# A change to a kernel

A Trainium2 kernel in raw Bass. Each change is traced through the code before it is run; then its result is given, and at the end why.

## The inputs

From the reference program:

~~~python
D_MODEL = 2048
BATCH = 1
SEQ = 128
DEPTH = 1
DEC_BATCH = 1
DEC_SEQ = 512
PAST_LEN = 128
GRID_W = 64
RW_HEADS = 16
RW_HEAD = 64
RW_DIM = RW_HEADS * RW_HEAD
DECAY_LORA = 64
AAA_LORA = 64
GATE_LORA = 128
RW_LN_EPS = 64e-5
HG_HEADS = 8
HG_DK = 128
HG_DV = 128
HG_KDIM = HG_HEADS * HG_DK
HG_VDIM = HG_HEADS * HG_DV
HG_CHUNK = 32
N_EXPERTS = 16
EXPERT_FF = 1024
CAPACITY_FACTOR = 2
NORM_EPS = 1e-6
N_MOD = 6
RW_COLS = 3 * RW_DIM + 2 * DECAY_LORA + 2 * AAA_LORA + GATE_LORA
HG_COLS = 3 * HG_KDIM + 2 * HG_VDIM
GATE_COLS = 2 * D_MODEL
IN_COLS = RW_COLS + HG_COLS + GATE_COLS
kernel_name = 'hybrid_rwkv7_hgrn2_ecmoe_diffusion_step'
_drawn_inputs = setup_inputs
def setup_inputs(seed: int = 0) -> dict:
    key = jax.random.key(seed)
    ks = iter(jax.random.split(key, 32))
    nrm = lambda shape, scale: jax.random.normal(next(ks), shape, jnp.float32) * scale
    uni = lambda shape, lo, hi: jax.random.uniform(next(ks), shape, jnp.float32, lo, hi)
    D = D_MODEL
    return {
        'x_prompt': nrm((BATCH, SEQ, D), 1.0),
        'x_sample': nrm((DEC_BATCH, DEC_SEQ, D), 1.0),
        'c': nrm((DEC_BATCH, D), 1.0),
        'state_rwkv': nrm((DEC_BATCH, DEPTH, 2, RW_HEADS, RW_HEAD, RW_HEAD), 0.5),
        'state_hgrn': nrm((DEC_BATCH, DEPTH, 2, HG_HEADS, HG_DK, HG_DV), 0.5),
        'c_ctx': nrm((D,), 1.0),
        'norm1_g': 1.0 + nrm((DEPTH, D), 0.02),
        'norm2_g': 1.0 + nrm((DEPTH, D), 0.02),
        'final_norm_g': 1.0 + nrm((D,), 0.02),
        'ada_w': nrm((DEPTH, D, N_MOD * D), D ** -0.5),
        'ada_b': nrm((DEPTH, N_MOD * D), 0.02),
        'w_in': nrm((DEPTH, D, IN_COLS), D ** -0.5),
        'rw_mu': uni((DEPTH, 2, RW_COLS), 0.0, 0.5),
        'rw_w0': uni((DEPTH, 2, RW_DIM), -5.0, 1.0),
        'rw_w2': nrm((DEPTH, 2, DECAY_LORA, RW_DIM), 0.5 * DECAY_LORA ** -0.5),
        'rw_a0': nrm((DEPTH, 2, RW_DIM), 0.5),
        'rw_a2': nrm((DEPTH, 2, AAA_LORA, RW_DIM), 0.5 * AAA_LORA ** -0.5),
        'rw_g2': nrm((DEPTH, GATE_LORA, RW_DIM), GATE_LORA ** -0.5),
        'rw_k_k': 0.85 + nrm((DEPTH, RW_DIM), 0.05),
        'rw_k_a': 1.0 + nrm((DEPTH, RW_DIM), 0.05),
        'rw_r_k': nrm((DEPTH, RW_HEADS, RW_HEAD), 0.1),
        'rw_ln_w': 1.0 + nrm((DEPTH, RW_DIM), 0.05),
        'rw_ln_b': nrm((DEPTH, RW_DIM), 0.02),
        'hg_lb': nrm((DEPTH + 1, 2, HG_KDIM), 1.0),
        'hg_norm_g': 1.0 + nrm((DEPTH, HG_VDIM), 0.02),
        'w_br_rwkv': nrm((DEPTH, RW_DIM, D), RW_DIM ** -0.5),
        'w_br_hgrn': nrm((DEPTH, HG_VDIM, D), HG_VDIM ** -0.5),
        'w_out': nrm((DEPTH, D, D), D ** -0.5),
        'moe_router': nrm((DEPTH, D, N_EXPERTS), D ** -0.5),
        'moe_w_gate': nrm((DEPTH, N_EXPERTS, D, EXPERT_FF), D ** -0.5),
        'moe_w_up': nrm((DEPTH, N_EXPERTS, D, EXPERT_FF), D ** -0.5),
        'moe_w_down': nrm((DEPTH, N_EXPERTS, EXPERT_FF, D), EXPERT_FF ** -0.5),
    }
def setup_inputs(seed=0):
    import zlib
    import numpy as np
    out = dict(_drawn_inputs(seed))
    spreads = {}
    factors = {'state_rwkv': 16.63,
     'state_hgrn': 8.0,
     'norm1_g': 2.673,
     'norm2_g': 3.02,
     'final_norm_g': 8.193,
     'rw_ln_w': 3.312,
     'rw_ln_b': 17.669,
     'hg_norm_g': 5.307}
    for name, (base, spread) in spreads.items():
        noise = np.random.default_rng([zlib.crc32(name.encode()), seed]).standard_normal(out[name].shape)
        drawn = base * np.exp(spread * noise) if base else spread * noise
        out[name] = jnp.asarray(drawn.astype(out[name].dtype))
    for name, factor in factors.items():
        out[name] = (out[name] * factor).astype(out[name].dtype)
    return out
~~~

## The kernel

This version passes the check below. Parts that the changes do not touch are left out, as marked.

~~~python
from contextlib import ExitStack, contextmanager
import math
import concourse.bass as bass
from concourse import mybir
P = 128
D = 2048
KT = D // P
NS, NP = 512, 128
T = NS + NP
TT = T // P
GRID_W = 64
RW_HEADS, RW_DIM = 16, 1024
PAIRS = RW_HEADS // 2
L = 64
NCH = T // L
BL = L // 2
HG_HEADS = 8
# ... lines 18 to 31 left out
AX_X = mybir.AxisListType.X
# ... lines 33 to 37 left out
    before = nc.snapshot_sems()
# ... lines 39 to 46 left out
def stage_modulation(nc, I, S):
    with ExitStack() as ctx:
# ... lines 49 to 58 left out
        part = [sb(f"part{i}", [P, 512]) for i in range(2)]
        cond, pick = S["cond"], S["pick"]
        ps = ctx.enter_context(nc.psum_tensor("psA", [P, 8, 512], F32))
# ... lines 62 to 108 left out
        def _(pool):
            C = S["consts"]
# ... lines 111 to 133 left out
        def _(pe):
# ... lines 135 to 154 left out
            def fold(n):
# ... lines 156 to 158 left out
                for c in range(4):
                    at = 8 * (n % 2) + 2 * c
                    mm = nc.tensor.matmul(ps[:, 3, at:at + 2], part[n % 2][:, c * P:(c + 1) * P], pick[:, :], start=True, stop=True)
# ... lines 162 to 178 left out
        def _(act):
            act.wait_ge(s_ptab, 3)
            nc.scalar.activation(th[:, :], S["ptab"][:, 0, C_S:C_S + 2 * KT], ACT.Tanh, scale=0.5).then_inc(s_th, 1)
            def copy(n):
# ... lines 183 to 185 left out
                nc.scalar.activation(part[n % 2][:, :], ps[:, n % BANKS, :], ACT.Copy).then_inc(s_part, 1)
# ... lines 187 to 194 left out
            nc.scalar.activation(std[:, :], ssq[:, :], ACT.Sqrt, scale=1.0 / D, bias=S["consts"]["eps"][:, 0:1]).then_inc(s_std, 1)
# ... lines 196 to 198 left out
        def _(dve):
# ... lines 200 to 218 left out
            for i in range(4):
                js = slice(4 * i, 4 * i + 4)
                dve.wait_ge(s_mod, 2 * i + 2)
                for m in range(2):
                    c = KT * m + 4 * i
                    ins = nc.vector.tensor_tensor(modT[:, c:c + 4, :], ps[:, 3, 8 * m:8 * m + 8].rearrange("p (n s) -> p n s", s=2),
# ... lines 225 to 246 left out
def make_masks(nc, pool, s_m, C):
# ... lines 248 to 271 left out
    link(nc.gpsimd.memset(C["ci"][:, :], 0.0))
    for h in range(2):
        link(nc.gpsimd.affine_select(out=C["ci"][L * h:L * h + L, :], in_=C["ci"][L * h:L * h + L, :],
# ... lines 275 to 295 left out
def stage_lora(nc, I, S):
    with ExitStack() as ctx:
# ... lines 298 to 302 left out
        ps = ctx.enter_context(nc.psum_tensor("psL", [P, 8, 512], F32))
# ... lines 304 to 325 left out
        def _(act):
            for i in range(3):
                act.wait_ge(s_p, i + 1)
                nc.scalar.activation(as_halves(raw[:, i, :]), half_view(ps, 2 * i), ACT.Copy).then_inc(s_raw, 1)
            act.wait_ge(s_mix, 1)
            nc.scalar.activation(lora[:, 0, :], lora[:, 0, :], ACT.Tanh).then_inc(s_th, 1)
            nc.scalar.activation(lora[:, 2, :], lora[:, 2, :], ACT.Tanh, scale=0.5).then_inc(s_th, 1)
# ... lines 333 to 349 left out
def stage_rwkv(nc, I, O, S):
    with ExitStack() as ctx:
        sb = lambda name, shape, dt=F32: ctx.enter_context(nc.sbuf_tensor(name, shape, dt))
        C = S["consts"]
        sems = {}
        def sem(name):
            if name not in sems:
                sems[name] = nc.alloc_semaphore("rw_" + name)
            return sems[name]
# ... lines 359 to 362 left out
        t1, t2, t3, t4, t5 = (sb(f"t{i}", [P, T]) for i in range(1, 6))
        lor = sb("lorasum", [P, 2, 2, T])
        gate = [sb(f"gate{i}", [P, T]) for i in range(2)]
        t6, t7, t8 = (raw[:, i, :] for i in range(3))
        pp, dp, tot = sb("pp", [P, 15]), sb("dp", [P, 9]), sb("tot", [P, NCH])
        both = range(2)
        KR, BK = ([sb(f"{n}{d}", [P, NCH, 2, L]) for d in both] for n in ("KR", "BK"))
        Bc, Kc, Ak, Rb, Rk = ([sb(f"{n}{d}", [P, NCH, L]) for d in both] for n in ("Bc", "Kc", "Ak", "Rb", "Rk"))
        X = [sb(f"X{d}", [P, NCH, 3, L]) for d in both]
        etot = [sb(f"etot{d}", [P, NCH]) for d in both]
        Sc = [sb(f"Sc{d}", [P, 2, L]) for d in both]
        Ec, nR, cSA = ([sb(f"{n}{d}", [P, L]) for d in both] for n in ("Ec", "nR", "cSA"))
        Vn = sb("Vn", [P, NCH, L])
        s0 = sout = sb("s0", [P, 2, L])
        ps = ctx.enter_context(nc.psum_tensor("psR", [P, 8, 512], F32))
        block = ctx.enter_context(nc.Block())
        g2, lora, ci = [S["lw"][:, i] for i in range(2)], S["lora"], C["ci"]
        blockones = C["bd"][:, 0].rearrange("p g l -> p (g l)")
        def cols(b, n, width, at=0):
            return ps[:, b, at:at + n * width].rearrange("p (c l) -> p c l", l=width)
        order = [[c if c < 8 else c for c in range(NCH)], [7 - j for j in range(8)] + [9, 8]]
        HALVES = ((0, 5), (5, 5))
        UNITS, LEV = len(HALVES), 5
        quarter = [slice(BL * i, BL * i + BL) for i in range(4)]
        column = [slice(BL * (i % 2), BL * (i % 2) + BL) for i in range(4)]
        near = [[2 * h + d for h in range(2)] for d in both]
        far = near[::-1]
        flat = lambda d, c: X[d][:, c].rearrange("p m l -> p (m l)")
        YT = X[0][:, :, 1, :].rearrange("p c (g l) -> p c g l", g=2)
        INV = 2 * UNITS * (LEV - 1)
        def tile_source(n):
            if n < 3:
                return n * RW_DIM
            r, i = divmod(n - 3, 7)
            return GATE0 + (4 * r + i) * P if i < 4 else (i - 4) * RW_DIM + (r + 1) * P
# ... lines 398 to 403 stand in the diff
        def _(sp):
            win = I["w_in"][0].rearrange("(k p) n -> p k n", p=P)
            for n in range(3, TILES):
                sp.wait_ge(sem("tile_done"), n - SLOTS + 1)
                c = tile_source(n)
                sp.dma_start(w[n % SLOTS][:, :, :], win[:, :, c:c + P]).then_inc(S["rw_in"][n % SLOTS], 16)
                if n >= 8 and (n - 8) % 7 == 0 and (n - 8) // 7 + 1 < PAIRS:
                    r = (n - 8) // 7 + 1
                    if r >= 2:
                        sp.wait_ge(sem("gate_sums"), r - 1)
                        sp.wait_ge(sem("lora_sums"), 2 * r - 2)
                    lora_weights(sp, I, S, r)
            for i in (2, 0, 1):
                n = TILES + (i - TILES) % SLOTS
                sp.wait_ge(sem("tile_done"), n - SLOTS + 1)
                c = HG0 + i * HG_DIM
                sp.dma_start(w[i][:, :, :], win[:, :, c:c + P]).then_inc(S["hg_in"][i], 16)
        @block.gpsimd
        def _(pool):
            for r in range(PAIRS):
                if r:
                    pool.wait_ge(sem("final_out"), 32 * r)
                for d in both:
                    pool.dma_start(s0[:, d, :], I["state_rwkv"][0, 0, d].rearrange("h v k -> (h v) k")[r * P:(r + 1) * P, :])\
                        .then_inc(sem("s0_in"), 16)
                def store_gate(i):
                    pool.wait_ge(sem("tile_taken"), first_gate(r) + i + 1)
                    pool.dma_start(S["gates"][4 * r + i], gate[i % 2][:, :]).then_inc(sem(f"gate_out{i % 2}"), 16)
                for i in range(2):
                    store_gate(i)
                for d in both:
                    for g, (c0, n) in enumerate(GROUPS):
                        pool.wait_ge(sem("m_ready"), (2 * r + d) * 3 + g + 1)
                        for q, at in zip(quarter, column):
                            nc.gpsimd.tensor_tensor(X[d][q, c0:c0 + n, 2, 0:BL], X[d][q, c0:c0 + n, 1, at], bcast(ci[q, at], n, 1), ALU.add)\
# ... lines 439 to 442 left out
                for d in both:
                    for i, (q, at) in enumerate(zip(quarter, column)):
                        nc.gpsimd.tensor_copy(X[d][q, :, 0, at], X[d][q, :, 2, 0:BL]).then_inc(sem("tt_placed"), 1)
                    for i in far[d]:
                        nc.gpsimd.memset(X[d][quarter[i], :, 0, BL * d:BL * d + BL], 0.0).then_inc(sem("tt_placed"), 1)
# ... lines 448 to 458 left out
        def _(pe):
            W = lambda name, n: pe.wait_ge(sem(name), n)
            done = [0]
            def fill(count):
                for p in range(done[0], min(done[0] + count, TILES * TILE)):
                    n, i = divmod(p, TILE)
                    h, k = divmod(i, KT)
                    if i == 0:
                        pe.wait_ge(S["rw_in"][n % SLOTS], 16 * (n // SLOTS + 1))
                        if n >= 2:
                            W("tile_taken", n - 1)
# ... lines 470 to 478 left out
            def heads(out, lhsT, rhs, start=True, stop=True, part=False):
                for h in range(2):
                    q = slice(L * h, L * h + L)
                    mm = nc.tensor.matmul(out[q], lhsT[q], rhs[q], start=start, stop=stop, skip_group_check=part)
                return mm
            def grams(r, d):
                for g, (c0, n) in enumerate(GROUPS):
# ... lines 486 to 488 left out
                    for c in range(c0, c0 + n):
                        mm = heads(cols(4, n, P)[:, c - c0, :], Bc[d][:, c, :], KR[d][:, c].rearrange("p g l -> p (g l)"))
# ... lines 491 to 493 left out
                    for c in range(c0, c0 + n):
                        mm = heads(cols(5, n, P)[:, c - c0, :], Kc[d][:, c, :], KR[d][:, c].rearrange("p g l -> p (g l)"))
# ... lines 496 to 498 left out
                    for c in range(c0, c0 + n):
                        mm = heads(cols(6, n, L)[:, c - c0, :], KR[d][:, c, 0, :], Bc[d][:, c, :])
# ... lines 501 to 503 left out
                    for c in range(c0, c0 + n):
                        heads(cols(7, n, P)[:, c - c0, 0:L], Bc[d][:, c, :], ci)
                        mm = heads(cols(7, n, P)[:, c - c0, L:P], Kc[d][:, c, :], ci)
# ... lines 507 to 511 left out
            def inverse(r):
# ... lines 513 to 518 left out
                for i in range(LEV):
                    for d in both:
                        for k, (c0, n) in enumerate(HALVES):
# ... lines 522 to 526 left out
                            for c in range(c0, c0 + n):
                                o = cols(4 + q % 4, n, 3 * BL)[:, c - c0, :]
                                if i == 0:
                                    N = lambda j: X[d][quarter[j], c, 0, column[j]]
                                    M = lambda j: X[d][quarter[j], c, 1, column[j]]
                                    blocks(o[:, 0:BL], M, N)
                                    mm = blocks(o[:, BL:L], N, M)
                                    continue
                                N = lambda j: X[d][quarter[j], c, 1, 0:BL]
                                M = lambda j: X[d][quarter[j], c, 1, BL:L]
                                if i < LEV - 1:
                                    blocks(o[:, 0:BL], M, N)
                                if i < LEV - 2:
                                    mm = blocks(o[:, BL:3 * BL], N, lambda j: flat(d, c)[quarter[j], 3 * BL:5 * BL])
                                else:
                                    mm = blocks(o[:, L:3 * BL], N, lambda j: X[d][quarter[j], c, 2, 0:BL])
                            mm.then_inc(sem("inv_sums"), 1)
                            fill(4)
                fill(5)
                W("inv_copied", INV * (r + 1))
                W("inv_added", INV * (r + 1))
                for k, (c0, n) in enumerate(HALVES):
                    y, t = cols(4 + 2 * k, n, BL), cols(5 + 2 * k, n, BL)
                    for c in range(c0, c0 + n):
                        for d in both:
                            for i, j in zip(near[d], far[d]):
                                nc.tensor.matmul(y[quarter[i], c - c0, :], X[d][quarter[j], c, 0, BL * d:BL * d + BL],
                                                 X[d][quarter[j], c, 2, 0:BL], start=True, stop=True)
                        for d in both:
                            for i in near[d]:
                                mm = nc.tensor.matmul(t[quarter[i], c - c0, :], X[d][quarter[i], c, 2, 0:BL], ci[quarter[i], column[i]],
                                                      start=True, stop=True)
                    mm.then_inc(sem("far_sums"), 1)
                fill(5)
                W("far_taken", UNITS * (r + 1))
                for c in range(NCH):
                    mm = blocks(cols(6, NCH, BL)[:, c, :], lambda j: YT[quarter[j], c, 1, :], lambda j: YT[quarter[j], c, 0, :])
                mm.then_inc(sem("corner"), 1)
            def scan(r):
# ... lines 566 to 589 stand in the diff
                        if hs:
# ... lines 591 to 605 stand in the diff
                if r:
                    W("round_done", r)
                    W("ln_root", r)
                for step in both:
                    if step:
                        W("lora_taken", 4 * r + 2)
                    for h in range(2):
                        for m in range(2):
                            q = slice(L * (m ^ step), L * (m ^ step) + L)
                            mm = nc.tensor.matmul(ps[:, 4 + 2 * m + h, 0:HALF], g2[r % 2][q, m, :], lora[q, m, h * HALF:(h + 1) * HALF],
                                                  start=True, stop=True)
                    mm.then_inc(sem("lora_sums"), 1)
                    fill(8)
                W("lora_taken", 4 * r + 4)
                W("kk_squares", r + 1)
                sums(blockones, t3[:, :], 4).then_inc(sem("kk_sums"), 1)
                W("mixed", 3 * r + 3)
                for c in range(NCH):
                    mm = heads(ps[:, 6 + c // 8, (c % 8) * L:(c % 8 + 1) * L], mix[:, 2, c * L:(c + 1) * L], ci)
                mm.then_inc(sem("v_turned"), 1)
                fill(76)
                W("v_taken", r + 1)
                W("kk_max", r + 1)
                for d in both:
                    for k in range(1, 5):
                        W("factors", 8 * r + 4 * d + k) if k == 4 else None
                    grams(r, d)
                inverse(r)
                fill(4)
                scan(r)
                fill(10)
                W("final_taken", 2 * r + 2)
                W("bonus_products", r + 1)
                sums(blockones, t1[:, :], 4).then_inc(sem("bonus_sums"), 1)
                W("y_taken", 2 * r + 2)
# ... lines 641 to 647 left out
                fill(first_gate(r + 1) * TILE - done[0])
        @block.scalar
        def _(act):
            W = lambda name, n: act.wait_ge(sem(name), n)
            A = nc.scalar.activation
            def take_raw(n, i, r):
# ... lines 654 to 656 left out
                A(as_halves(raw[:, i, :]), half_view(ps, 2 * (n % 2)), ACT.Copy).then_inc(sem("tile_taken"), 1)
            def take_gate(r, i):
                n, k = first_gate(r) + i, 2 * r + i // 2
# ... lines 660 to 662 left out
                A(as_halves(gate[i % 2][:, :]), half_view(ps, 2 * (n % 2)), ACT.Tanh, scale=0.5).then_inc(sem("tile_taken"), 1)
            for i in range(3):
                take_raw(i, i, 0)
            for r in range(PAIRS):
                last = r == PAIRS - 1
                W("derived", r + 1)
                for step in both:
                    W("lora_sums", 2 * r + step + 1)
                    for m in range(2):
                        d = m ^ step
                        A(as_halves(lor[:, d, m, :]), half_view(ps, 4 + 2 * m), ACT.Tanh, scale=0.5, bias=dp[:, 3 + 2 * m + d:4 + 2 * m + d])\
                            .then_inc(sem("lora_taken"), 1)
                W("kk_raw", r + 1)
                A(t3[:, :], kk[:, :], ACT.Square).then_inc(sem("kk_squares"), 1)
                W("v_turned", r + 1)
                A(Vn[:, :, :].rearrange("p c l -> p (c l)"), ps[:, 6:8, :].rearrange("p a n -> p (a n)")[:, 0:T], ACT.Copy).then_inc(sem("v_taken"), 1)
                W("kk_max", r + 1)
                A(t4[:, :], t4[:, :], ACT.Sqrt).then_inc(sem("kk_root"), 1)
                for d in both:
                    W("logs", 2 * r + d + 1)
                    A(etot[d][:, :], tot[:, :], ACT.Exp).then_inc(sem("exps"), 1)
                    A(t6, t5[:, :], ACT.Exp).then_inc(sem("exps"), 1)
                    A(t7, t4[:, :], ACT.Exp).then_inc(sem("exps"), 1)
                    A(t8, t4[:, :], ACT.Exp, scale=-1.0).then_inc(sem("exps"), 1)
                    take_gate(r, d)
                for d in both:
                    for g, (c0, n) in enumerate(GROUPS):
                        W("bk_turned", (2 * r + d) * 3 + g + 1)
                        A(BK[d][:, c0:c0 + n].rearrange("p c g l -> p (c g l)"), ps[:, 7, 0:n * P], ACT.Copy).then_inc(sem("bk_taken"), 1)
                for i in range(LEV - 1):
                    for d in both:
                        for k, (c0, n) in enumerate(HALVES):
                            q = (i * 2 + d) * UNITS + k
                            w = L if i < LEV - 2 else BL
                            if q == 2:
                                take_gate(r, 2)
                            if q == 11:
                                take_gate(r, 3)
                            W("inv_sums", 2 * UNITS * LEV * r + q + 1)
                            A(X[d][:, c0:c0 + n, 1, 0:w], cols(4 + q % 4, n, 3 * BL)[:, :, 0:w], ACT.Copy).then_inc(sem("inv_copied"), 1)
                if not last:
                    take_raw(first_gate(r) + 4, 0, r + 1)
                for k, (c0, n) in enumerate(HALVES):
                    W("far_sums", UNITS * r + k + 1)
                    A(YT[:, c0:c0 + n], ps[:, 4 + 2 * k:6 + 2 * k, 0:n * BL].rearrange("p g (c l) -> p c g l", c=n), ACT.Copy)\
                        .then_inc(sem("far_taken"), 1)
# ... lines 709 to 715 stand in the diff
                if not last:
                    take_raw(first_gate(r) + 5, 1, r + 1)
                W("y_centred", r + 1)
                A(t2[:, :], t4[:, :], ACT.Square).then_inc(sem("y_squares"), 1)
                W("var_sums", r + 1)
                A(as_halves(t5[:, :]), half_view(ps, 6), ACT.Sqrt, scale=1.0 / L, bias=C["eps"][:, 1:2]).then_inc(sem("ln_root"), 1)
                if not last:
                    take_raw(first_gate(r) + 6, 2, r + 1)
        @block.vector
        def _(dve):
            W = lambda name, n: dve.wait_ge(sem(name), n)
            V = nc.vector
            line = [0]
            def link(ins):
                line[0] += 1
                ins.then_inc(sem("vector_line"), 1)
                W("vector_line", line[0])
            def did(ins, name, n):
                ins.then_inc(sem(name), 1)
                W(name, n)
            for r in range(PAIRS):
                link(V.tensor_copy(pp[:, :], S["ptab"][:, 1, 0:120].rearrange("p (n e) -> p n e", e=PAIRS)[:, :, r]))
                link(V.tensor_tensor(dp[:, 0:3], pp[:, 0:3], pp[:, 3:6], ALU.add))
                link(V.tensor_scalar(dp[:, 0:3], dp[:, 0:3], -1.0, 1.0, ALU.mult, ALU.add))
                link(V.tensor_scalar(dp[:, 3:7], pp[:, 9:13], 0.5, None, ALU.mult))
                link(V.tensor_scalar(dp[:, 7:8], pp[:, 7:8], 0.5, None, ALU.mult))
                did(V.tensor_scalar(dp[:, 8:9], pp[:, 7:8], -0.5, 1.0, ALU.mult, ALU.add), "derived", r + 1)
                for i in range(3):
                    W("tile_taken", i + 1 if r == 0 else first_gate(r) - 3 + i + 1)
                    mix_neighbours(nc, link, mix[:, i, :], raw[:, i, :], dp[:, i:i + 1], pp[:, i:i + 1], pp[:, 3 + i:4 + i])
                    dve.sem_inc(sem("mixed"), 1)
                rT, kT, vT = mix[:, 0, :], mix[:, 1, :], mix[:, 2, :]
                did(V.tensor_scalar(kk[:, :], kT, pp[:, 6:7], None, ALU.mult), "kk_raw", r + 1)
                W("kk_sums", r + 1)
                did(V.tensor_scalar(as_halves(t4[:, :]), half_view(ps, 4), 1e-24, None, ALU.max), "kk_max", r + 1)
                W("kk_root", r + 1)
                link(V.reciprocal(t4[:, :], t4[:, :]))
                link(V.tensor_tensor(kk[:, :], kk[:, :], t4[:, :], ALU.mult))
                for d in both:
# ... lines 755 to 770 left out
                    if d == 0:
                        did(V.tensor_tensor(t5[:, :], t4[:, :], l1, ALU.subtract), "logs", 2 * r + 1)
                    else:
                        link(V.tensor_tensor(chunks(t5[:, :]), bcast(tot[:, :], L, 2), chunks(t4[:, :]), ALU.subtract))
                        did(V.tensor_tensor(t4[:, :], t5[:, :], l1, ALU.add), "logs", 2 * r + 2)
                    W("exps", 8 * r + 4 * d + 4)
                    V.tensor_tensor(KR[d][:, :, 0, :], chunks(kk[:, :]), chunks(t6), ALU.mult).then_inc(sem("factors"), 1)
                    V.tensor_tensor(KR[d][:, :, 1, :], chunks(rT), chunks(t7), ALU.mult).then_inc(sem("factors"), 1)
                    V.tensor_tensor(Bc[d][:, :, :], chunks(l2), chunks(t8), ALU.mult).then_inc(sem("factors"), 1)
                    did(V.tensor_tensor(Kc[d][:, :, :], chunks(t3[:, :]), chunks(t8), ALU.mult), "factors", 8 * r + 4 * d + 4)
                dve.sem_inc(sem("raw_free"), 1)
                for d in both:
                    mNT, mI, mN, mA = (0, 1, 2, 4) if d == 0 else (2, 3, 0, 5)
                    for g, (c0, n) in enumerate(GROUPS):
                        u = (2 * r + d) * 3 + g
                        cs = slice(c0, c0 + n)
                        G1, G2, G3 = cols(4, n, P), cols(5, n, P), cols(6, n, L)
                        mask = lambda m: bcast(C["cm"][:, m], n, 1)
                        W("g1", u + 1)
                        V.tensor_tensor(X[d][:, cs, 1, :], G1[:, :, 0:L], mask(mNT), ALU.mult).then_inc(sem("m_ready"), 1)
                        W("m_ready", u + 1)
                        dve.sem_inc(sem("g1_taken"), 1)
                        V.tensor_tensor(Rb[d][:, cs, :], G1[:, :, L:P], mask(mI), ALU.mult).then_inc(sem("g1_taken"), 1)
                        W("g2", u + 1)
                        V.tensor_tensor(Ak[d][:, cs, :], G2[:, :, 0:L], mask(mA), ALU.mult).then_inc(sem("g2_taken"), 1)
                        V.tensor_tensor(Rk[d][:, cs, :], G2[:, :, L:P], mask(mI), ALU.mult).then_inc(sem("g2_taken"), 1)
                        W("g3", u + 1)
                        V.tensor_tensor(X[d][:, cs, 0, :], G3, mask(mN), ALU.mult).then_inc(sem("g3_taken"), 1)
                for i in range(1, LEV):
                    for d in both:
                        for k, (c0, n) in enumerate(HALVES):
                            q = (i * 2 + d) * UNITS + k
                            W("inv_sums", 2 * UNITS * LEV * r + q + 1)
                            if i < LEV - 1:
                                W("inv_copied", inv_copied(r, q))
                            if i > 1:
                                W("inv_added", inv_added(r, q - 2 * UNITS))
                            V.tensor_tensor(X[d][:, c0:c0 + n, 2, 0:BL], X[d][:, c0:c0 + n, 2, 0:BL], cols(4 + q % 4, n, 3 * BL)[:, :, L:3 * BL],
                                            ALU.add).then_inc(sem("inv_added"), 1)
                W("corner", r + 1)
                for d in both:
                    for i in near[d]:
                        V.tensor_copy(X[d][quarter[i], :, 0, BL * (1 - d):BL * (1 - d) + BL], cols(6, NCH, BL)[quarter[i]])\
# ... lines 814 to 820 stand in the diff
                for j in range(NCH):
# ... lines 822 to 836 stand in the diff
                            c = order[d][j + 1]
                            W(f"state_ready{d}", 11 * r + j + 2)
                            link(V.tensor_scalar(Ec[d][:, :], Sc[d][:, q, :], etot[d][:, c:c + 1], None, ALU.mult))
                link(V.tensor_tensor(t1[:, :], kds[:, :], rT, ALU.mult))
                did(V.tensor_scalar(t1[:, :], t1[:, :], pp[:, 8:9], None, ALU.mult), "bonus_products", r + 1)
                for d in both:
                    W("final_turned", 2 * r + d + 1)
                    if r:
                        W("final_out", 32 * r)
                    V.tensor_copy(sout[:, d, :], ps[:, 4 + d, 0:L]).then_inc(sem("final_ready"), 1)
                    W("final_ready", 2 * r + d + 1)
                    dve.sem_inc(sem("final_taken"), 1)
                W("bonus_sums", r + 1)
                V.tensor_tensor(as_halves(t3[:, :]), half_view(ps, 4), as_halves(vT), ALU.mult).then_inc(sem("bonus_ready"), 1)
                W("mean_sums", r + 1)
                did(V.scalar_tensor_tensor(out=as_halves(t4[:, :]), in0=half_view(ps, 6), scalar=-1.0 / L,
                                           in1=as_halves(ysum[:, :]), op0=ALU.mult, op1=ALU.add), "y_centred", r + 1)
                W("ln_root", r + 1)
                link(V.reciprocal(t5[:, :], t5[:, :]))
                link(V.tensor_tensor(t4[:, :], t4[:, :], t5[:, :], ALU.mult))
                link(V.tensor_scalar(t4[:, :], t4[:, :], pp[:, 13:14], pp[:, 14:15], ALU.mult, ALU.add))
                W("bonus_ready", r + 1)
                link(V.tensor_tensor(t4[:, :], t4[:, :], t3[:, :], ALU.add))
                W("gate_sums", r + 1)
                if r:
                    W("outr_out", 16 * r)
                did(V.tensor_tensor(as_halves(outr[:, :]), as_halves(t4[:, :]), half_view(ps, 4), ALU.mult), "round_done", r + 1)
HLEV = (1, 2, 4, 8, 16, 32, 64)
HKINDS = 5
def stage_hgrn(nc, I, O, S):
    with ExitStack() as ctx:
        sb = lambda name, shape, dt=F32: ctx.enter_context(nc.sbuf_tensor(name, shape, dt))
        C = S["consts"]
        sems = {}
        def sem(name):
            if name not in sems:
                sems[name] = nc.alloc_semaphore("hg_" + name)
            return sems[name]
# ... lines 875 to 879 left out
        both = range(2)
# ... lines 881 to 892 left out
        ps = ctx.enter_context(nc.psum_tensor("psH", [P, 8, 512], F32))
# ... lines 894 to 896 left out
        TILES = HG_HEADS * HKINDS
# ... lines 898 to 904 left out
        def _(sp):
            win = I["w_in"][0].rearrange("(k p) n -> p k n", p=P)
            s0 = lambda d: I["state_hgrn"][0, 0, d].rearrange("h k v -> (h k) v")
# ... lines 908 to 919 left out
            for r in range(HG_HEADS):
# ... lines 921 to 923 left out
                for d, c in ((0, 0), (1, TT - 2)):
                    sp.dma_start(st[d][:, c, :], s0(d)[r * P:(r + 1) * P, :]).then_inc(sem("s0_in"), 16)
# ... lines 926 to 933 left out
                if r == HG_HEADS - 2:
                    sp.wait_ge(sem("projected"), TILES)
# ... lines 936 to 958 left out
        def _(pe):
# ... lines 960 to 962 left out
            def fill(count):
                for p in range(done[0], min(done[0] + count, TILES * TILE)):
# ... lines 965 to 978 left out
            for r in range(HG_HEADS):
# ... lines 980 to 1026 left out
                fill(min((r + 2) * HKINDS * TILE, TILES * TILE) - done[0])
        @block.scalar
        def _(act):
# ... lines 1030 to 1032 left out
            A(lbp[:, 0, :], lbp[:, 0, :], ACT.Tanh, scale=0.5).then_inc(sem("lb_tanh"), 1)
            def take_raw(r, kinds):
                for i in kinds:
# ... lines 1036 to 1042 left out
                    if tan is not None:
                        t = A(as_halves(th[:, tan, :]), src, ACT.Tanh, scale=0.5)
                    if raw is not None:
                        t = A(as_halves(halfraw[:, raw[0], :]), src, ACT.Copy, scale=raw[1])
                    t.then_inc(sem("raw_taken"), 1)
            take_raw(0, range(HKINDS))
            for r in range(HG_HEADS):
                last = r == HG_HEADS - 1
                W("v_turned", r + 1)
                A(vn[:, :, :].rearrange("p a b -> p (a b)"), wide(4), ACT.Copy).then_inc(sem("vn_ready"), 1)
                if not last:
                    take_raw(r + 1, range(3))
                for d in both:
                    W("k_turned", 2 * r + d + 1)
                    A(kn[d][:, :, :].rearrange("p a b -> p (a b)"), wide(4 + 2 * d), ACT.Copy).then_inc(sem("kn_ready"), 1)
# ... lines 1058 to 1062 left out
                A(as_halves(rt[:, :]), half_view(ps, 6), ACT.Sqrt, scale=1.0 / P, bias=C["eps"][:, 0:1]).then_inc(sem("norm_root"), 1)
# ... lines 1064 to 1066 left out
        def _(dve):
# ... lines 1068 to 1076 left out
            def did(ins, name, n):
                ins.then_inc(sem(name), 1)
                W(name, n)
# ... lines 1080 to 1086 left out
            for r in range(HG_HEADS):
# ... lines 1088 to 1096 left out
                did(V.tensor_tensor(qs[1][:, :], key[0][:, :], key[1][:, :], ALU.add), "diag_ready", r + 1)
# ... lines 1098 to 1103 left out
                def scale(l):
# ... lines 1105 to 1122 left out
                def take(g):
                    W("grams", grams(r, g))
                    did(V.copy_predicated(att[:, :, :], i32(bcast(hm[:, g, :], TT, 1)), wide(gram_bank(g)).rearrange("p (c t) -> p c t", t=P)),
                        "att_taken", grams(r, g))
                scale(0)
# ... lines 1128 to 1130 left out
                for l in range(NL):
                    if l + 1 < NL:
                        scale(l + 1)
# ... lines 1134 to 1143 left out
                for d in both:
                    W("kv_sums", 2 * r + d + 1)
                    did(V.tensor_copy(fin[:, d, :], tok(4 + 2 * d, TT - 1)), "fin_ready", 2 * r + d + 1)
# ... lines 1147 to 1157 left out
                did(V.tensor_tensor(o1[:, :], wide(4), rt[:, :], ALU.mult), "o_scaled", r + 1)
                did(V.scalar_tensor_tensor(out=S["br"][:, 1, r, :], in0=o1[:, :], scalar=S["ptab"][:, 2, HGN + r:HGN + r + 1], in1=sgate[:, :],
# ... lines 1160 to 1164 left out
def stage_merge(nc, I, S):
    with ExitStack() as ctx:
# ... lines 1167 to 1172 left out
        part = [sb(f"mpart{i}", [P, 512]) for i in range(2)]
# ... lines 1174 to 1180 left out
        ps = ctx.enter_context(nc.psum_tensor("psM", [P, 8, 512], F32))
# ... lines 1182 to 1213 left out
        def _(pe):
            def fold(j, s=0):
# ... lines 1216 to 1218 left out
                if j in GATES:
                    mm = nc.tensor.matmul(ps[:, 7, :], S["pickb"][:, s, :], part[j % 2][:, :], start=True, stop=True)
                else:
                    for c in range(4):
                        mm = nc.tensor.matmul(ps[:, 7, 2 * c:2 * c + 2], part[j % 2][:, c * P:(c + 1) * P], pick[:, :], start=True, stop=True)
# ... lines 1224 to 1250 left out
        def _(act):
            for j in range(KT):
# ... lines 1253 to 1255 left out
                nc.scalar.activation(part[j % 2][:, :], ps[:, 6, :], ACT.Copy).then_inc(s_part, 1)
# ... lines 1257 to 1295 left out
def stage_out_norm(nc, I, S):
    with ExitStack() as ctx:
# ... lines 1298 to 1304 left out
        wr, part = sb("wr", [P, KT, 32]), sb("rpart", [P, P])
# ... lines 1306 to 1308 left out
        ps = ctx.enter_context(nc.psum_tensor("psO", [P, 8, 512], F32))
# ... lines 1310 to 1320 left out
        bank = lambda n, t: (5 * n + t) % 8 if n < LAST else (7, 0)[t % 2]
        uses = [(n, t) for n in range(NG) for t in range(TT)]
        order = {u: i for i, u in enumerate(uses)}
        taken = lambda n, t: max([i for i, u in enumerate(uses[:order[n, t]]) if bank(*u) == bank(n, t)], default=-1)
# ... lines 1325 to 1359 left out
        def _(pe):
# ... lines 1361 to 1388 left out
            def logits(t):
                pe.wait_ge(s_rc, t + 1)
                nc.tensor.matmul(ps[:, 6, t * NE:(t + 1) * NE], part[:, :], S["pick16"][:, :], start=True, stop=True).then_inc(s_lg, 1)
# ... lines 1392 to 1427 left out
        def _(act):
            A = nc.scalar.activation
            def squares(n, t):
                u = order[n, t]
# ... lines 1432 to 1435 left out
            def halves(t):
                s = 0 if t < TT - 1 else 1
                act.wait_ge(s_ht, t + 1)
                for k in range(8):
                    A(h2T[:, k, t * P:(t + 1) * P], ps[:, 1 + k // 4, (k % 4) * P:(k % 4 + 1) * P], ACT.Identity,
                      scale=A2[:, k, s:s + 1], bias=modT[:, 3 * KT + k, s:s + 1]).then_inc(s_h2a, 1)
            def copy(t):
# ... lines 1443 to 1445 left out
                A(part[:, :], ps[:, 5, 0:P], ACT.Copy).then_inc(s_rc, 1)
# ... lines 1447 to 1449 left out
            for t in range(TT):
                squares(LAST, t)
                act.wait_ge(s_v, t + 1)
                A(root[:, t:t + 1], var[:, t:t + 1], ACT.Sqrt, scale=1.0 / D, bias=S["consts"]["eps"][:, 0:1]).then_inc(s_root, 1)
# ... lines 1454 to 1463 left out
        def _(dve):
            V = nc.vector
            def products(n, t):
                u, s = order[n, t], 0 if t < TT - 1 else 1
# ... lines 1468 to 1476 left out
            def norm(t):
                dve.wait_ge(s_q, order[LAST, t] + 1)
# ... lines 1479 to 1524 left out
def expert_order():
    gate_up = lambda e: [("gu", e, k, g) for k in range(KT // KC) for g in range(2)]
    down = lambda e: [("dn", e, m, 0) for m in range(FF // P)]
    order = gate_up(0)
    for e in range(1, NE):
        order = order + gate_up(e) + down(e - 1)
    return order + down(NE - 1)
# ... lines 1532 to 1546 left out
def stage_experts(nc, I, S):
    with ExitStack() as ctx:
# ... lines 1549 to 1557 left out
        order = expert_order()
        place = {c: n for n, c in enumerate(order)}
# ... lines 1560 to 1573 left out
        ps = ctx.enter_context(nc.psum_tensor("psE", [P, 8, 512], F32))
# ... lines 1575 to 1584 left out
        def _(sp):
            for n in range(EARLY, len(order)):
# ... lines 1587 to 1629 left out
        def _(pe):
            ident = S["consts"]["ident"]
            T = nc.tensor.transpose
# ... lines 1633 to 1733 left out
        def _(act):
            A = nc.scalar.activation
            for e in range(NE):
                act.wait_ge(s_gus, e + 1)
                A(hid[:, :], ps[:, 0, :], ACT.Tanh, scale=0.5).then_inc(s_tanh, 1)
                A(hidp[:, :], ps[:, 2, 0:256], ACT.Tanh, scale=0.5).then_inc(s_tanh, 1)
# ... lines 1740 to 1742 left out
                A(hidTp[:, :, :, :].rearrange("p m c s -> p (m c s)"), ps[:, 7, 0:256], ACT.Copy).then_inc(s_hidT, 1)
                act.wait_ge(s_ht, 2 * e + 2)
                A(hidT[:, :, :, :].rearrange("p m c s -> p (m c s)"), ps[:, 6, :], ACT.Copy).then_inc(s_hidT, 1)
# ... lines 1746 to 1825 left out
def stage_final(nc, I, O, S):
    with ExitStack() as ctx:
# ... lines 1828 to 1847 left out
        def _(act):
            A = nc.scalar.activation
            for t in range(TT):
# ... lines 1851 to 1855 left out
                A(root[:, t:t + 1], ssq[:, t:t + 1], ACT.Sqrt, scale=1.0 / D, bias=S["consts"]["eps"][:, 0:1]).then_inc(s_root, 1)
# ... lines 1857 to 1867 left out
def build_layer(nc, I, O):
    with ExitStack() as ctx:
        sb = lambda name, shape, dt=F32: ctx.enter_context(nc.sbuf_tensor(name, shape, dt))
        S = {"consts": {"ident": sb("ident", [P, P]), "bd": sb("bdmask", [P, 1, 2, L]), "cm": sb("cmask", [P, 6, L]),
                        "ci": sb("cident", [P, L]), "ns": sb("nstart", [P, T]), "ones": sb("ones", [P, P]), "eps": sb("epsv", [P, 2])},
# ... lines 1873 to 1885 left out
        with nc.sbuf_tensor("hT", [P, KT, T], F32) as hT, nc.sbuf_tensor("slot0", [P, KT, P], F32) as w0,\
                nc.sbuf_tensor("slot1", [P, KT, P], F32) as w1, nc.sbuf_tensor("slot2", [P, KT, P], F32) as w2:
            S["hT"], S["slots"] = hT, [w0, w1, w2]
            with nc.sbuf_tensor("lora", [P, 3, T], F32) as lora, nc.sbuf_tensor("lw", [P, 2, 3, P], F32) as lw:
# ... lines 1890 to 1913 left out
def kernel(**inputs):
# ... lines 1915 to 1918 left out
    arrays, I, O = {}, {}, {}
    for name in _INS:
        a = _np.ascontiguousarray(inputs[name])
        arrays[f"in_{name}"] = a
        I[name] = nc.dram_tensor(f"in_{name}", a.shape, F32, kind="ExternalInput").ap()
# ... lines 1924 to 1928 left out
~~~

## The check

Each version is built for the chip and then run in the instruction-level simulator with its race detector on. The run must end, and the outputs must be finite and agree with the reference within bounds. A version can fail by a data race, a semaphore race, a deadlock, NaN or inf, wrong values, a read of memory that it has not written, or a refusal by the build. The simulator fills memory that was never written with NaN and refuses most reads of bytes that still belong to an earlier tile.

## Change 1, to the kernel above

~~~diff
--- before.py
+++ after.py
@@ -398,6 +398,8 @@
         TILES = 3 + 7 * PAIRS - 3
         TILE = 2 * KT
         first_gate = lambda r: 3 + 7 * r
+        scan_bank = lambda r, d, j: (4 if j % 2 == 0 else 2 * (1 - r % 2)) + d
+        scan_part = lambda r, d, j, i: ps[:, scan_bank(r, d, j), i * L:(i + 1) * L]
         inv_copied = lambda r, q: r * INV + q + 1
         inv_added = lambda r, q: r * INV + q + 1 - 2 * UNITS
         @block.sync
@@ -566,24 +568,27 @@
                 W("tt_placed", 12 * (r + 1))
                 W("corner_placed", 4 * (r + 1))
                 W("s0_in", 32 * (r + 1))
-                St = [ps[:, 4 + d, 0:L] for d in both]
-                Rs = [ps[:, 4 + d, L:2 * L] for d in both]
-                Sa = [ps[:, 4 + d, 2 * L:3 * L] for d in both]
+                W("tile_taken", min(first_gate(r) + 5, TILES))
                 Yv = lambda c: ps[:, 6, c * L:(c + 1) * L] if c < 8 else ps[:, 7, (c - 8) * L:(c - 7) * L]
-                for d in both:
-                    heads(St[d], s0[:, d, :], ci).then_inc(sem("s0_turned"), 1)
+                def from_values(j):
+                    for d in both:
+                        c = order[d][j]
+                        heads(scan_part(r, d, j, 1), Ak[d][:, c, :], Vn[:, c, :], stop=j == 8, part=True)
+                        mm = heads(scan_part(r, d, j, 0), BK[d][:, c, 1, :], Vn[:, c, :], start=False, stop=False, part=True)
+                        if j == 8:
+                            mm.then_inc(sem(f"r_sums{d}"), 1)
+                for d in both:
+                    heads(scan_part(r, d, 1, 0), s0[:, d, :], ci).then_inc(sem("s0_turned"), 1)
+                from_values(0)
                 for j in range(NCH):
                     q = j % 2
                     hs = j != 8
                     begun = j in (0, 8)
                     for d in both:
-                        c = order[d][j]
                         W(f"state_ready{d}", 11 * r + j + 1)
-                        heads(Rs[d], Ak[d][:, c, :], Vn[:, c, :], stop=not hs, part=True)
-                        mm = heads(St[d], BK[d][:, c, 1, :], Vn[:, c, :], start=False, stop=False, part=True)
                         if hs:
-                            mm = heads(Rs[d], KR[d][:, c, 0, :], Sc[d][:, q, :], start=False, part=True)
-                        mm.then_inc(sem(f"r_sums{d}"), 1)
+                            heads(scan_part(r, d, j, 1), KR[d][:, order[d][j], 0, :], Sc[d][:, q, :], start=False, part=True)\
+                                .then_inc(sem(f"r_sums{d}"), 1)
                     for d in both:
                         c = order[d][j]
                         heads(Yv(c), Vn[:, c, :], Rk[d][:, c, :], start=begun and d == 0, stop=False, part=True)
@@ -591,15 +596,18 @@
                             heads(Yv(c), Sc[d][:, q, :], KR[d][:, c, 1, :], start=False, stop=False, part=True)
                     for d in both:
                         W(f"nr_ready{d}", 10 * r + j + 1)
-                        heads(Sa[d], X[d][:, order[d][j], 0, :], nR[d], start=False, part=True).then_inc(sem(f"sa_sums{d}"), 1)
+                        heads(scan_part(r, d, j, 2), X[d][:, order[d][j], 0, :], nR[d], start=False, part=True).then_inc(sem(f"sa_sums{d}"), 1)
+                    if j + 1 < NCH:
+                        from_values(j + 1)
+                    for d in both:
+                        W(f"sa_ready{d}", 10 * r + j + 1)
+                        heads(scan_part(r, d, j, 0), BK[d][:, order[d][j], 0, :], cSA[d], start=False, part=True).then_inc(sem(f"state_sums{d}"), 1)
                     for d in both:
                         c = order[d][j]
-                        W(f"sa_ready{d}", 10 * r + j + 1)
-                        heads(St[d], BK[d][:, c, 0, :], cSA[d], start=False, part=True).then_inc(sem(f"state_sums{d}"), 1)
                         heads(Yv(c), cSA[d], Rb[d][:, c, :], start=False, part=True).then_inc(sem("y_sums"), 1)
                 for d in both:
                     W(f"state_ready{d}", 11 * r + 11)
-                    heads(St[d], Sc[d][:, 0, :], ci).then_inc(sem("final_turned"), 1)
+                    heads(ps[:, 4 + d, 0:L], Sc[d][:, 0, :], ci).then_inc(sem("final_turned"), 1)
             fill(3 * TILE)
             for r in range(PAIRS):
                 pe.wait_ge(S["lw_in"][r % 2], 80 * (r // 2 + 1))
@@ -709,7 +717,7 @@
                 for j in range(NCH):
                     for d in both:
                         W(f"r_sums{d}", 10 * r + j + 1)
-                        A(nR[d][:, :], ps[:, 4 + d, L:2 * L], ACT.Copy, scale=-1.0).then_inc(sem(f"nr_ready{d}"), 1)
+                        A(nR[d][:, :], scan_part(r, d, j, 1), ACT.Copy, scale=-1.0).then_inc(sem(f"nr_ready{d}"), 1)
                 W("y_sums", 20 * r + 20)
                 A(ysum[:, 0:NS], ps[:, 6, :], ACT.Copy).then_inc(sem("y_taken"), 1)
                 A(ysum[:, NS:T], ps[:, 7, 0:NP], ACT.Copy).then_inc(sem("y_taken"), 1)
@@ -814,7 +822,7 @@
                             .then_inc(sem("corner_placed"), 1)
                 for d in both:
                     W("s0_turned", 2 * r + d + 1)
-                    did(V.tensor_copy(Sc[d][:, 0, :], ps[:, 4 + d, 0:L]), f"state_ready{d}", 11 * r + 1)
+                    did(V.tensor_copy(Sc[d][:, 0, :], scan_part(r, d, 1, 0)), f"state_ready{d}", 11 * r + 1)
                 for d in both:
                     c = order[d][0]
                     link(V.tensor_scalar(Ec[d][:, :], Sc[d][:, 0, :], etot[d][:, c:c + 1], None, ALU.mult))
@@ -822,15 +830,15 @@
                     q = (j + 1) % 2
                     for d in both:
                         W(f"sa_sums{d}", 10 * r + j + 1)
-                        V.tensor_copy(cSA[d][:, :], ps[:, 4 + d, 2 * L:3 * L]).then_inc(sem(f"sa_ready{d}"), 1)
+                        V.tensor_copy(cSA[d][:, :], scan_part(r, d, j, 2)).then_inc(sem(f"sa_ready{d}"), 1)
                     for d in both:
                         c = order[d][j]
                         W(f"state_sums{d}", 10 * r + j + 1)
                         if j == 8:
-                            V.tensor_scalar(Sc[d][:, q, :], ps[:, 4 + d, 0:L], etot[d][:, c:c + 1], None, ALU.mult)\
+                            V.tensor_scalar(Sc[d][:, q, :], scan_part(r, d, j, 0), etot[d][:, c:c + 1], None, ALU.mult)\
                                 .then_inc(sem(f"state_ready{d}"), 1)
                         else:
-                            V.scalar_tensor_tensor(out=Sc[d][:, q, :], in0=ps[:, 4 + d, 0:L], scalar=etot[d][:, c:c + 1], in1=Ec[d][:, :],
+                            V.scalar_tensor_tensor(out=Sc[d][:, q, :], in0=scan_part(r, d, j, 0), scalar=etot[d][:, c:c + 1], in1=Ec[d][:, :],
                                                    op0=ALU.mult, op1=ALU.add).then_inc(sem(f"state_ready{d}"), 1)
                     if j != 9 and j != 7:
                         for d in both:
~~~

### Trace

1. Hunks in order.
 - Hunk 1 adds `scan_bank` (even j: bank 4+d; odd j: bank 2*(1-r%2)+d) and `scan_part` (64-column slice i of that bank).
 - Hunk 2 adds a `tile_taken` wait, moves the s0 turn to the j=1 bank, and adds `from_values(j)`, which issues Ak·Vn into part 1 and BK1·Vn into part 0, with an `r_sums` increment only at j=8. The loop keeps only KR·Sc.
 - Hunk 3 moves Sa to part 2, issues `from_values(j+1)` after it, then both state sums, then both cSA·Rb products. The final turn is written out as bank 4+d.
 - Hunk 4 is the ACT read of part 1.
 - Hunks 5 and 6 are the DVE reads of parts 0 and 2.

2. Do banks 0-3 belong to the projection tiles? ACT takes tile n from `half_view(ps, 2 * (n % 2))`, so tile n occupies banks 2*(n%2) and the next one. The printed PE fills of a round are 8+8, 76, 20 times 4 in `inverse`, 5+5, and 4 before `scan`: 16, 92, 172, 182, 186. With TILE=32, each round starts at first_gate(r)*32, because the closing fill ends there. So 186 lies in tile first_gate(r)+5, which covers 160..191. `scan` itself contains no fill.

3. Parity of the open tile: for r=0 it is tile 8, banks 0 and 1, and odd j uses 2 and 3. For r=1 it is tile 15, banks 2 and 3, and odd j uses 0 and 1. For r=6 it is tile 50, banks 0 and 1, and odd j uses 2 and 3. The open accumulation is never in a scan bank. Its `has_written` bits are therefore untouched, since the Trainium skill's PSUM page says a first matmul clears only its own 2 KiB bank.

4. Could unseen lines in `grams` or at the head of `inverse` hold fills that move this count? They are left out. The printed ACT order is consistent with none: `take_gate(r, 2)` at q=2 needs 96 matmuls, and 92 plus the fill after q=0 gives 96. The margin to tile +6 is 6 matmuls. This stays a small residual risk.

5. The opposite banks last held tile first_gate(r)+4. Has ACT read it? `W("tile_taken", min(first_gate(r) + 5, TILES))`: for r=0 this is 8, made of three raws, four gates and `take_raw(first_gate(r) + 4, ...)`, exactly 8. For r=7, first_gate is 52 and TILES is 3+56-3=56, so the wait is min(57,56)=56, reached by gate tile 55. No deadlock follows: ACT issues these reads before the `far_taken` activations, which PE has already awaited in `inverse`. Tile first_gate(r)+4 was complete at 160.

6. After the scan, `fill(10)` reaches 196, so tile first_gate(r)+6 starts in the scan's odd banks. Could it overtake a reader of j=9? PE waited for `nr_ready` and `sa_ready` at 10r+10 and, before the final turn, for `state_ready` at 11r+11 for both d. The last three readers of those banks are covered.

7. The bits inside a scan bank at j=0: `heads(scan_part(r, d, j, 1), ...)` has start=True by default, which clears the bits in all four quadrants over the two heads and sets part 1. Part 0 follows with start=False on clear bits, so it overwrites. KR·Sc then adds onto part 1. Sa in part 2 has start=False on clear bits and overwrites. BK0·cSA adds onto part 0. At j=1 the bank holds the turned s0 in part 0 with bits set; the start=True in part 1 clears them, so s0 is overwritten rather than added. At j=8 the same clear drops older state, and DVE uses no Ec there.

8. Is the turned s0 read before `from_values(1)` overwrites it? DVE copies `scan_part(r, d, 1, 0)` and increments `state_ready{d}` to 11r+1. PE waits for that for both d at j=0, ahead of `from_values(1)`.

9. Middle trip, j=5: `from_values(6)` writes bank 4+d, whose last step was 4. Its ACT read gave `nr_ready` 10r+5, its cSA copy gave `sa_ready` 10r+5, its state read gave `state_ready` 11r+6. PE awaited the first two at j=4 and the third at the start of j=5. Meanwhile DVE reads step 5 from the odd bank, a different bank, so no collision arises with `from_values(6)`.

10. Collisions within one bank: Sa is issued after `nr_ready{d}`, hence after ACT has read part 1. The state sum follows `sa_ready{d}`, hence after DVE has read part 2. KR·Sc at j+1 goes to the other bank while DVE may still read for the other d. Each d has its own bank.

11. First `from_values(0)`, bank 4+d: the far sums there were read by ACT before `far_taken`, awaited in `inverse`. `corner` lies in bank 6, and `corner_placed` is awaited. Operands: Vn is covered by `v_taken`. Ak was produced with `g2_taken` before the long inverse phase, and DVE's later `corner_placed` follows it on a strict FIFO queue. BK comes from ACT copies ahead of its inverse and far copies. The explicit `g2_taken` and `bk_taken` waits are in lines left out.

12. Counters. `r_sums{d}`: nine from the loop (j other than 8) plus one in `from_values(8)`, issued at j=7 after step 7's increment; order 1..10 holds. ACT may now rewrite nR for j=8 early. Its increment comes from a matmul after the j=7 Sa, and the skill's TensorE page says matmuls complete in program order, so nR has been consumed. ACT reads bank 4+d part 1 then, and PE's next write to that bank, Sa of j=8, awaits `nr_ready` 10r+9.

13. cSA and Sc reuse: cSA·Rb now trails the state sums, but DVE rewrites cSA only on the next `sa_sums{d}`, from a later matmul. Sc slot j%2 is rewritten on `state_sums{d}` of step j+1, after every step-j matmul that reads it. `y_sums` stays at 20 per round.

14. Cycle check: PE sends Sa for both d, then `from_values` without waits, then `sa_ready0`, state 0, `sa_ready1`, state 1. DVE copies both cSA before awaiting `state_sums0`. No circular wait. At j=9, `j + 1 < NCH` stops the issue of step 10.

15. Final turn: `ps[:, 4 + d, 0:L]` last belonged to j=8, whose state was read by `state_ready` 11r+10. DVE reads the same bank under `final_turned`, and `bonus_sums` follows `final_taken`. The operands are 64-column slices in one bank, legal for PE, ACT and DVE.

16. Weighing: no fault found. The riskiest new access is the scan's write into projection banks. It is closed by the parity of `2 * (1 - r % 2)` against the tile at count 186 together with `W("tile_taken", min(first_gate(r) + 5, TILES))`. Hidden fills are the only remaining doubt. The forecast is a pass.

Verdict before the run: it passes the check (chance of passing: 88 in 100).

### Result

The version passed the check. It also gave the right result on a Trainium2 chip.

## Why change 1 passed

A near version failed with a data race:

~~~text
PsumBankConflict: PSUM bank conflict (core 0): Activation READ(psR) and the earlier PE WRITE(psR) both use PSUM bank 4, partitions 0-31, and nothing orders them: the earlier instruction is PE instruction #1700 and engine Activation is only synchronized with PE instructions through #1699.
Prior Instruction I-2951 :  PE Matmult out=[dt.float32@psR_set+2048:[[4096, 64], [1, 64]]] in=[dt.float32@Vn_set:[[640, 64], [1, 64]], dt.float32@BK0_set+64:[[1280, 64], [1, 64]]] start_tensor_calc=False stop_tensor_calc=False tile_size=(64, 64) tile_position=(0, 0) 
[cut]
~~~

From that version to this one (the hunks that bear on the fault; 2 others are left out):

~~~diff
--- before.py
+++ after.py
@@ -399,4 +399,6 @@
         TILE = 2 * KT
         first_gate = lambda r: 3 + 7 * r
+        scan_bank = lambda r, d, j: (4 if j % 2 == 0 else 2 * (1 - r % 2)) + d
+        scan_part = lambda r, d, j, i: ps[:, scan_bank(r, d, j), i * L:(i + 1) * L]
         inv_copied = lambda r, q: r * INV + q + 1
         inv_added = lambda r, q: r * INV + q + 1 - 2 * UNITS
@@ -567,10 +569,16 @@
                 W("corner_placed", 4 * (r + 1))
                 W("s0_in", 32 * (r + 1))
-                St = [ps[:, 4 + d, 0:L] for d in both]
-                Rs = [ps[:, 4 + d, L:2 * L] for d in both]
-                Sa = [ps[:, 4 + d, 2 * L:3 * L] for d in both]
+                W("tile_taken", min(first_gate(r) + 5, TILES))
                 Yv = lambda c: ps[:, 6, c * L:(c + 1) * L] if c < 8 else ps[:, 7, (c - 8) * L:(c - 7) * L]
-                for d in both:
-                    heads(St[d], s0[:, d, :], ci).then_inc(sem("s0_turned"), 1)
+                def from_values(j):
+                    for d in both:
+                        c = order[d][j]
+                        heads(scan_part(r, d, j, 1), Ak[d][:, c, :], Vn[:, c, :], stop=j == 8, part=True)
+                        mm = heads(scan_part(r, d, j, 0), BK[d][:, c, 1, :], Vn[:, c, :], start=False, stop=False, part=True)
+                        if j == 8:
+                            mm.then_inc(sem(f"r_sums{d}"), 1)
+                for d in both:
+                    heads(scan_part(r, d, 1, 0), s0[:, d, :], ci).then_inc(sem("s0_turned"), 1)
+                from_values(0)
                 for j in range(NCH):
                     q = j % 2
@@ -578,14 +586,9 @@
                     begun = j in (0, 8)
                     for d in both:
-                        c = order[d][j]
                         W(f"state_ready{d}", 11 * r + j + 1)
-                        mm = heads(Rs[d], Ak[d][:, c, :], Vn[:, c, :], stop=not hs, part=True)
                         if hs:
-                            mm = heads(Rs[d], KR[d][:, c, 0, :], Sc[d][:, q, :], start=False, part=True)
-                        mm.then_inc(sem(f"r_sums{d}"), 1)
-                        heads(St[d], BK[d][:, c, 1, :], Vn[:, c, :], start=False, stop=False, part=True)
+                            heads(scan_part(r, d, j, 1), KR[d][:, order[d][j], 0, :], Sc[d][:, q, :], start=False, part=True)\
+                                .then_inc(sem(f"r_sums{d}"), 1)
                     for d in both:
-                        W(f"nr_ready{d}", 10 * r + j + 1)
-                        heads(Sa[d], X[d][:, order[d][j], 0, :], nR[d], start=False, part=True).then_inc(sem(f"sa_sums{d}"), 1)
                         c = order[d][j]
                         heads(Yv(c), Vn[:, c, :], Rk[d][:, c, :], start=begun and d == 0, stop=False, part=True)
@@ -593,11 +596,17 @@
                             heads(Yv(c), Sc[d][:, q, :], KR[d][:, c, 1, :], start=False, stop=False, part=True)
                     for d in both:
+                        W(f"nr_ready{d}", 10 * r + j + 1)
+                        heads(scan_part(r, d, j, 2), X[d][:, order[d][j], 0, :], nR[d], start=False, part=True).then_inc(sem(f"sa_sums{d}"), 1)
+                    if j + 1 < NCH:
+                        from_values(j + 1)
+                    for d in both:
+                        W(f"sa_ready{d}", 10 * r + j + 1)
+                        heads(scan_part(r, d, j, 0), BK[d][:, order[d][j], 0, :], cSA[d], start=False, part=True).then_inc(sem(f"state_sums{d}"), 1)
+                    for d in both:
                         c = order[d][j]
-                        W(f"sa_ready{d}", 10 * r + j + 1)
-                        heads(St[d], BK[d][:, c, 0, :], cSA[d], start=False, part=True).then_inc(sem(f"state_sums{d}"), 1)
                         heads(Yv(c), cSA[d], Rb[d][:, c, :], start=False, part=True).then_inc(sem("y_sums"), 1)
                 for d in both:
                     W(f"state_ready{d}", 11 * r + 11)
-                    heads(St[d], Sc[d][:, 0, :], ci).then_inc(sem("final_turned"), 1)
+                    heads(ps[:, 4 + d, 0:L], Sc[d][:, 0, :], ci).then_inc(sem("final_turned"), 1)
             fill(3 * TILE)
             for r in range(PAIRS):
@@ -709,5 +718,5 @@
                     for d in both:
                         W(f"r_sums{d}", 10 * r + j + 1)
-                        A(nR[d][:, :], ps[:, 4 + d, L:2 * L], ACT.Copy, scale=-1.0).then_inc(sem(f"nr_ready{d}"), 1)
+                        A(nR[d][:, :], scan_part(r, d, j, 1), ACT.Copy, scale=-1.0).then_inc(sem(f"nr_ready{d}"), 1)
                 W("y_sums", 20 * r + 20)
                 A(ysum[:, 0:NS], ps[:, 6, :], ACT.Copy).then_inc(sem("y_taken"), 1)
~~~

The easiest break is a PE write into a scan bank while ACT copies part 1 of that bank to `nR`. In the near version `mm.then_inc(sem(f"r_sums{d}"), 1)` came first, and `heads(St[d], BK[d][:, c, 1, :], Vn[:, c, :], ...)` followed it into the same bank. The message fits: ACT is synchronized only through PE #1699, while #1700 writes `psR_set+2048`, which is 4 × 512, from `Vn_set` and `BK0_set+64`. That is part 0 of bank 4, probably at j=0, d=0.

Here `from_values` issues this BK·Vn write before the increment that releases ACT. For j other than 8, `r_sums` sits on the later KR·Sc matmul; at j=8 it sits on the BK·Vn matmul itself. PE writes that bank again only after `nr_ready`, with Sa. `from_values(j + 1)` goes to the other bank, by `scan_bank`.

The rule is in the message and in the Trainium skill's PSUM page: two engines may not touch one bank and quadrant unordered, even at different columns. The kernel before the change was protected by putting the BK·Vn matmul ahead of its `mm.then_inc`. That the near version also collides on a chip is not run.

The trace in hindsight. The forecast was right. Steps 7 to 10 and 12 decide it: the recounted bank alternation, the waits before each bank is reused, and ten `r_sums` increments per direction and round. The trace never states the near version's exact hazard, a BK·Vn write after the `r_sums` increment of its own step; step 7 gives the order that excludes it, and step 10 treats only Sa, the state sum and the next step's KR·Sc.

Steps 2 to 6 recount: 186 fills, open tile first_gate(r)+5, and 56 as the last `tile_taken` bound. Step 4 rested on left-out lines in `grams` and `inverse`, step 11 on unseen `g2_taken` and `bk_taken` waits. The pass speaks against a fault in either, without showing those lines.

To carry over. When matmuls are moved around a semaphore increment that releases a PSUM reader, check that every PE write to that bank, other columns included, is issued no later than the matmul carrying the increment, or waits for the reader. When banks are alternated, also recount which bank the interleaved fill work holds at that moment.
